# A change to a kernel

A Trainium2 kernel in raw Bass. Each change is traced through the code before it is run; then its result is given, and at the end why.

## The inputs

From the reference program:

~~~python
D_MODEL = 1024
BATCH = 1
SEQ = 256
DEPTH = 2
DEC_BATCH = 8
DEC_SEQ = 1
PAST_LEN = 2048
PAGE_SIZE = 128
N_EVEN = (DEPTH + 1) // 2
N_ODD = DEPTH // 2
GLA_HEADS = 4
GLA_DV = D_MODEL // 2 // GLA_HEADS
GLA_DK = GLA_DV // 2
GLA_KW = GLA_HEADS * GLA_DK
GLA_VW = GLA_HEADS * GLA_DV
GLA_GATE_RANK = 16
GLA_TAU = 16.0
GLA_CHUNK = 16
CONV_CH = D_MODEL // 2
CONV_WIDTH = 31
IN0_SIZES = (GLA_KW, GLA_KW, GLA_VW, GLA_VW, GLA_GATE_RANK, 2 * CONV_CH)
IN0_WIDTH = sum(IN0_SIZES)
MIX0_WIDTH = GLA_VW + CONV_CH
POOL_WINDOWS = (2, 4, 8, 16)
POOL_GROUPS = len(POOL_WINDOWS)
POOL_GC = D_MODEL // POOL_GROUPS
POOL_BUF = max(POOL_WINDOWS) - 1
MOE_GROUPS = 4
MOE_EXPERTS = 4
MOE_TOPK = 2
MOE_FF = 512
ALPHA = (2 * DEPTH) ** 0.25
BETA = (8 * DEPTH) ** -0.25
LN_EPS = 1e-5
kernel_name = "hybrid_gla_conformer_pool_hmoe_step"
~~~

The reference program's inputs, by name, type and shape:

~~~text
x_prompt: float32 [1, 256, 1024]
x_sample: float32 [8, 1, 1024]
state_gla: float32 [1, 8, 4, 64, 128]
state_conv: float32 [1, 8, 30, 512]
state_pool: float32 [1, 8, 15, 1024]
c_prompt: float32 [1, 1024]
c_sample: float32 [8, 1024]
w_ada: float32 [2, 2, 1024, 3072]
b_ada: float32 [2, 2, 3072]
ln_g: float32 [2, 2, 1024]
ln_b: float32 [2, 2, 1024]
w_in_even: float32 [1, 1024, 2576]
w_a2: float32 [1, 16, 256]
b_a: float32 [1, 256]
gla_norm_g: float32 [1, 512]
conv_w: float32 [1, 31, 512]
conv_b: float32 [1, 512]
conv_ln_g: float32 [1, 512]
conv_ln_b: float32 [1, 512]
w_out_even: float32 [1, 1024, 1024]
w_grp_pool: float32 [1, 4, 256, 256]
pool_scale: float32 [1, 1024]
w_out_odd: float32 [1, 1024, 1024]
w_coarse: float32 [2, 1024, 4]
b_coarse: float32 [2, 4]
w_fine: float32 [2, 4, 1024, 4]
b_fine: float32 [2, 4, 4]
w_gate: float32 [2, 4, 4, 1024, 512]
w_up: float32 [2, 4, 4, 1024, 512]
w_down: float32 [2, 4, 4, 512, 1024]
~~~

## The kernel

This version passes the check below. Parts that the changes do not touch are left out, as marked.

~~~python
from contextlib import ExitStack
import numpy as np
import concourse.bass as bass
from concourse import mybir
F32 = mybir.dt.float32
I32 = mybir.dt.int32
BF16 = mybir.dt.bfloat16
ALU = mybir.AluOpType
ACT = mybir.ActivationFunctionType
AX_X = mybir.AxisListType.X
P = 128
D = 1024
KD = D // P
SEQ = 256
NS = 8
T = SEQ + NS
# ... lines 17 to 26 left out
C = 32
MAXCH = EXPERTS + (2 * T) // C + 1
STEPS = (T + C - 1) // C
ALPHA = (2 * 2) ** 0.25
EPS = 1e-5
TAU = 16.0
LEVELS = 7
RAMP = 16
# ... lines 35 to 40 stand in the diff
K_ID, K_ONE, K_TRI = 0, 128, 256
K_MASK = 384
K_SELB = K_MASK + LEVELS * 128
K_TOKENS = K_SELB + NS * DK
K_SLOT = K_TOKENS + SEQ + 4 * NS
K_BASE = K_SLOT + C
# ... lines 47 to 55 left out
K_ALL = K_NONE + EXPERTS
NSLOT = 10
RING = 6
# ... lines 59 to 66 stand in the diff
             (("ada", 14), 3), ((0, 0, 0), 4), ((0, 0, 1), 5), ((0, 1, 2), 8), ((0, 0, 2), 0)]
    plan += [((0, e, i), HOMES[0][(3 * e + i) % NSLOT]) for e in range(2, EXPERTS) for i in range(3)]
    plan += [(("ada", 15), 3), (("ada", 16), 9), (("ada", 17), 4), (("out1", 0), 5), (("out1", 1), 0), (("ada", 18), 1),
# ... lines 70 to 72 left out
    plan += [((1, e, i), HOMES[1][(3 * e + i) % NSLOT]) for e in range(3, EXPERTS) for i in range(3)]
    return plan
PLAN = load_plan()
SLOT = dict(PLAN)
FILL = {n: [s for m, s in PLAN[:i + 1] if len(m) == 2].count(SLOT[n]) for i, (n, _) in enumerate(PLAN)}
ORDER = [n for n, _ in PLAN]
def last_held(name):
    return [n for n in ORDER[:ORDER.index(name)] if SLOT[n] == SLOT[name]][-1:]
def shape_constants():
# ... lines 82 to 91 left out
    for q in range(4):
        k[C * q:C * (q + 1), K_TOKENS + SEQ + NS * q:K_TOKENS + SEQ + NS * (q + 1)] = SEQ + 1 + np.arange(NS)
    k[:, K_TOKENS + SEQ:K_TOKENS + SEQ + 4 * NS][k[:, K_TOKENS + SEQ:K_TOKENS + SEQ + 4 * NS] == 0] = -1.0
    k[:, K_SLOT:K_SLOT + C] = np.arange(C) - C
    k[:, K_BASE:K_BASE + MAXCH + 2] = C * np.arange(MAXCH + 2)
    k[:, K_NCH] = -1.0
    k[:, K_NCH + 1:K_NCH + STEPS] = C * np.arange(1, STEPS)
# ... lines 99 to 101 left out
    for w, win in enumerate(WINDOWS):
        k[:, K_RCNT + RAMP * w:K_RCNT + RAMP * (w + 1)] = win / np.minimum(win, np.arange(RAMP) + 1)
    for b in range(NS):
        k[b, K_SELB + DK * b:K_SELB + DK * (b + 1)] = 1.0
        for j in range(PBUF):
            for w, win in enumerate(WINDOWS):
# ... lines 108 to 116 left out
class Steps:
    def __init__(self, eng, sem):
        self.eng, self.sem, self.value, self.done = eng, sem, {}, []
    def __call__(self, ins, signal=None):
        s = self.sem if signal is None else signal
# ... lines 122 to 125 left out
    def sync(self, back=0):
        if len(self.done) > back:
            self.eng.wait_ge(*self.done[-1 - back])
def build(nc, I, O):
    with ExitStack() as ctx:
        def sb(name, shape, dt=F32):
            return ctx.enter_context(nc.sbuf_tensor(name, shape, dt))
        def sem(name):
            return ctx.enter_context(nc.semaphore(name))
# ... lines 135 to 139 left out
        vec = sb("vec", [P, V_ALL])
# ... lines 141 to 144 left out
        ada = sb("ada", [P, 4, 24, 9])
# ... lines 146 to 175 left out
        hf, t1f, t2f, af = (b[:, :, :].rearrange("p k t -> p (k t)") for b in (h, t1, t2, acc))
# ... lines 177 to 179 left out
        att = t2f[:, 0:HEADS * 3 * P].rearrange("p (h b t) -> p h b t", h=HEADS, b=3)
        kltm = t2f[:, HEADS * (SEQ + P):HEADS * (SEQ + 2 * P)].rearrange("p (a n) -> p a n", a=4)
        vtm = af[:, 0:2 * FF].rearrange("p (a n) -> p a n", a=2)
        vstm = af[:, 2 * FF:3 * FF]
        cs = af[:, 0:2 * D].rearrange("p (a n) -> p a n", a=2)
        conv_prod = part(2 * FF).rearrange("p (a n) -> p a n", a=2)
        wrep = part(FF)
        alr = stat[:, :]
# ... lines 188 to 192 left out
        SHARED = [(c, j) for c in (1, 3) for j in range(TAPS)] + [(2, j) for j in range(TAPS - 4, TAPS)]
        NSHARED = len(SHARED)
        rstd4 = la[:, 0, :]
# ... lines 196 to 202 stand in the diff
        pb = part(KD * PW).rearrange("p (k t) -> p k t", k=KD)
        wgrp = part(4 * 2 * SEQ).rearrange("p (g c n) -> p g c n", g=4, c=2)
        pbuf = con[:, K_MASK:K_MASK + D]
# ... lines 206 to 214 left out
        both = part(2 * TT * C).rearrange("p (i t c) -> p i t c", i=2, t=TT)
        pk = part(TT * C).rearrange("p (t c) -> p t c", t=TT)
        NCH = MAXCH + 1
        hot_r = t1f[:, 0:2 * TT * C].rearrange("p (i t c) -> p i t c", i=2, t=TT)
# ... lines 219 to 247 left out
        rowsA = t2f[:, 0:3 * P].rearrange("p (a n) -> p a n", a=3)
        ident = con[:, K_ID:K_ID + P]
# ... lines 250 to 252 left out
        banks = ctx.enter_context(nc.psum_tensor("bank", [P, 8, 512], F32))
        bank = [banks[:, i, :] for i in range(8)]
        ASIDE = (12, 13, 14, 22, 23)
# ... lines 256 to 261 stand in the diff
        fold = cT[:, 9 * KD:9 * KD + 18].rearrange("p (h w) -> p h w", h=2)
        GFIN, ROUTE = bank[0][:, 0:2 * DV], bank[6][:, 256:512]
        RANKS = bank[0][:, 0:64]
# ... lines 265 to 274 left out
        GROUPS = (3, 0, 1, 2)
        GROUP_TILES = [2 * g + c for g in GROUPS for c in range(2)]
        s_con, s_rows, s_x, s_c, s_small, s_state = map(sem, (
            "constants_in", "vectors_in", "x_in", "c_in", "small_in", "state_in"))
        s_mix1 = sem("mixer1_small_in")
        s_con2 = sem("masks_in")
        s_conv = sem("conv_small_in")
        s_final = sem("final_rows_in_out")
        final_rows = ring[:, 4, 0:2 * D].rearrange("p (i n) -> p i n", i=2)
        FINAL_AFFINE = {n: I[n].rearrange("l s d -> (l s) d")[3:4, :] for n in ("ln_g", "ln_b")}
        XT = [banks[:, 0:2, :], banks[:, 2:4, :], banks[0:NS, 6:8, :]]
        moments = stat[:, 64:76].rearrange("p (h n) -> p h n", h=2)
# ... lines 287 to 296 left out
        unit_in = {i: sem(f"slot_filled{i}") for i in range(NSLOT) if not RING <= i < NSLOT - 1}
        first_in, down_in = ([sem(f"{n}_in{j}") for j in range(4)] for n in ("first_matrix", "down"))
        second_in, second_in2 = ([sem(f"{n}_in{j}") for j in range(3)] for n in ("second_matrix", "second_matrix_rest"))
        s_out = sem("stored")
        act_n, dve_n, pool_n = sem("act_steps"), sem("dve_steps"), sem("pool_steps")
        ev = {}
        def E(name):
            if name not in ev:
                ev[name] = sem(name)
            return ev[name]
        def unit_free(eng, name):
            for n in last_held(name):
                if n[0] == "ada":
                    eng.wait_ge(E("ada_units"), n[1] + 1)
                elif n[0] == "in":
                    eng.wait_ge(E("z_done"), Z_TILES.index((n[1], 3)) + 1)
# ... lines 313 to 319 stand in the diff
            return 4096 * (s + 1) if s < RING else 4096 * (RING + 1) + LATE0 + 4096 * (s - RING) if s < NSLOT - 1 else 0
        def gate_first(l, e):
            return at(SLOT[(l, e, 0)]) < at(SLOT[(l, e, 1)])
        def gate_and_up(l, e):
            a, b = sorted(at(SLOT[(l, e, i)]) for i in range(2))
# ... lines 325 to 329 left out
        def slot(name, m):
            return held(SLOT[name]).rearrange("p (k n) -> p k n", k=m)
        def bcast(ap, shape):
            return ap.broadcast_to(shape)
        w_in = I["w_in_even"][0]
# ... lines 335 to 342 stand in the diff
            if kind == "ada":
                return ada_slice(n)
            if kind == "in":
                a = zcols["q" if n == "qk" else n]
                return ksplit(w_in[:, a:a + FF])
            return ksplit(I["w_out_even" if kind == "out0" else "w_out_odd"][0][:, FF * n:FF * (n + 1)])
        ONCE = {n: sem(n) for n in ("table_ready", "bounds_ready", "hots_ready", "tabs_done", "tabs_copied",
                                 "samples_copied", "samples_turned")}
        M = [{**ONCE, **{n: sem(f"{n}{l}") for n in (
            "pick_half", "picked", "gathered", "chunk_ready", "gu_half", "gu_done", "silu_done", "hid_done", "hid_turned", "down_done", "y_copied", "scat_ready", "scattered")}} for l in range(2)]
        LN_BASE = [0, KD, 2 * KD + 1, 3 * KD + 1]
        VEC_ROWS = []
        for col, t, r0, name in ((0, 0, 0, "b_ada"), (V_LNG, 1, 0, "ln_g"), (V_LNB, 1, 32, "ln_b"),
                                 (V_BA, 1, 64, "b_a"), (V_GN, 1, 66, "gla_norm_g"), (V_CB, 1, 70, "conv_b"),
                                 (V_CLG, 1, 74, "conv_ln_g"), (V_CLB, 1, 78, "conv_ln_b"),
                                 (V_PS, 1, 82, "pool_scale"), (V_CW, 2, 0, "conv_w")):
# ... lines 359 to 365 stand in the diff
            return vec[:, V_LNB + KD * idx + k:V_LNB + KD * idx + k + 1]
# ... lines 367 to 373 stand in the diff
            if k < ACT_TILES:
                eng.wait_ge(E("ln_h"), ACT_TILES * idx + k + 1)
            else:
# ... lines 377 to 379 left out
        def tap(j, c):
            return vec[:, V_CW + j * CC + c:V_CW + j * CC + c + 1]
        ATTENTION = ("v_tr0", "v_tr1", "vs_tr", "hist_done", "o_done", "kl_tr", "conv_rows_tr", "gfin_done", "os_done")
        def attended(name):
            return E("attention_step"), ATTENTION.index(name) + 1
        block = ctx.enter_context(nc.Block())
        @block.sync
        def _(sp):
            sp.dma_start(cs[0:1, 0, :], I["c_prompt"]).then_inc(s_c, 16)
            sp.dma_start(cs[1:9, 0, :], I["c_sample"]).then_inc(s_c, 16)
# ... lines 390 to 395 stand in the diff
                return w.rearrange("(p k) n -> p k n", p=P)
            def fill_expert(l, e, i):
                if i == 0:
                    sp.dma_start(slot((l, e, i), KD), expert_unit(l, i, e)).then_inc(first_in[e % 4], 16)
                elif i == 1:
                    for half in range(2):
                        fill_half(l, e, half)
                else:
                    sp.dma_start(slot((l, e, i), KF), expert_unit(l, i, e)).then_inc(down_in[e % 4], 16)
            def fill_half(l, e, half):
                ks = slice(KD // 2 * half, KD // 2 * (half + 1))
                sp.dma_start(slot((l, e, 1), KD)[:, ks, :], expert_unit(l, 1, e)[:, ks, :])\
                    .then_inc((second_in, second_in2)[half][e % 3], 16)
            def through(l, e):
                return sp.value_load(tab[l][0:1, e + 1:e + 2], min_val=1, max_val=MAXCH)
            def fill_rest(l):
                sp.wait_ge(M[l]["table_ready"], l + 1)
                for e in range(3, EXPERTS):
                    chunks = through(l, e - 3)
                    for half in range(2):
                        sp.wait_ge(M[l][("gu_half", "gu_done")[half]], chunks)
                        fill_half(l, e, half)
                    fill_expert(l, e, 2)
                    sp.wait_ge(M[l]["down_done"], chunks)
# ... lines 420 to 426 stand in the diff
                if name == ("ada", 5):
                    for l in range(2):
                        sp.dma_start(wr[:, l, :, 0:4], I["w_coarse"][l].rearrange("(k p) n -> p k n", p=P))\
                            .then_inc(s_mix1, 16)
                        for g in range(4):
                            sp.dma_start(wr[:, l, :, 4 + 4 * g:8 + 4 * g],
                                           I["w_fine"][l, g].rearrange("(k p) n -> p k n", p=P)).then_inc(s_mix1, 16)
                        sp.dma_start(br[0:4, l:l + 1], I["b_coarse"][l:l + 1, :].rearrange("l n -> n l")).then_inc(s_mix1, 16)
                        sp.dma_start(br[4:20, l:l + 1], I["b_fine"][l:l + 1].rearrange("l g e -> (g e) l"))\
# ... lines 436 to 497 left out
            for i, n in enumerate(("ln_g", "ln_b")):
                sp.dma_start(final_rows[:, i, :], FINAL_AFFINE[n].broadcast_to([P, D])).then_inc(s_final, 16)
# ... lines 500 to 503 left out
            for n, (a, b) in enumerate(FINAL_PARTS):
# ... lines 505 to 507 left out
        def _(pe):
            mm, tr = nc.tensor.matmul, nc.tensor.transpose
            pending = []
            def keep_warm(n, b):
                for _ in range(n):
                    mm(bank[b][:, 0:2 * P], ident, con[:, 0:2 * P], start=True, stop=True)
            def ada_unit(i, columns=True):
                if i == 0:
                    pe.wait_ge(E("cT_ready"), 1)
                if i >= 1:
                    pe.wait_ge(E("ada_rows_copied"), i)
                unit_ready(pe, ("ada", i))
                w = slot(("ada", i), KD)
                for k in range(KD):
                    for hf in range(2):
                        r = 64 * (k % 2) + 32 * hf
                        last = mm(ada_rows_bank(i)[r:r + 32, 0:2 * P], cT[:, 9 * k:9 * k + 32], w[:, k, 2 * P * hf:2 * P * (hf + 1)],
                                  start=(k < 2), stop=(k >= KD - 2), tile_position=(0, r))
                last.then_inc(E("ada_units"), 1)
                if columns:
                    ada_columns()
                pending.append(i)
            def ada_columns():
# ... lines 531 to 537 stand in the diff
                pe.wait_ge(E("ada_rows_copied"), i + 1)
                for b in range(2):
                    o = ada_bank(i)[:, 36 * n:36 * (n + 1)].rearrange("p (h b w) -> p b h w", h=2, b=2)[:, b]
                    last = mm(o, ada_rows[:, i % 2, P * b:P * (b + 1)], fold, start=True, stop=True)
                last.then_inc(E("ada_tr"), 1)
            def column_sums(name, src, dst):
                n = len(src)
                for i in range(n):
                    last = mm(dst, ones, src[i], start=(i == 0), stop=(i == n - 1))
                last.then_inc(E(name), 1)
            def partial_sums(dst, src, tiles, first):
                for q, m in enumerate(tiles):
                    last = mm(dst[C * q:C * (q + 1), :], ones[:, 0:C], src[:, m, :], start=first is not False, stop=not first,
                              tile_position=(0, C * q))
# ... lines 552 to 555 left out
            def layer_norm_sum(idx, half):
                pe.wait_ge(E("ln_r"), LN_BASE[idx] + 4 * half + 4)
                last = partial_sums(MEAN_PART[idx], t1, range(4 * half, 4 * half + 4), not half)
                if half:
                    last.then_inc(E("ln_part_done"), 1)
            def layer_norm_sum_x(idx):
                keep_warm(3, 7)
                for half in range(2):
                    pe.wait_ge(E("ln_r"), LN_BASE[idx] + 4 * half + 5)
                    last = partial_sums(MEAN_PART[idx], x, range(4 * half, 4 * half + 4), not half)
# ... lines 566 to 568 left out
            def layer_norm_var(idx):
                for half in range(2):
                    pe.wait_ge(E("ln_sq"), 4 * idx + 2 * half + 2)
                    last = partial_sums(VAR_PART[idx], t2, range(4 * half, 4 * half + 4), not half)
# ... lines 573 to 575 left out
            def token_major(use, src):
                for t in range(TT):
                    n = min(P, T - t * P)
                    for hf in range(2):
                        b = bank[2 * t + hf]
                        for m in range(4):
                            last = tr(b[0:n, P * m:P * (m + 1)], src[:, 4 * hf + m, t * P:t * P + n], ident)
                        last.then_inc(E("tm_tr"), 1)
            def token_major_out():
                def turn_x(t, k):
                    n = min(P, T - t * P)
                    return tr(XT[t][:, k // 4, P * (k % 4):P * (k % 4 + 1)], x[:, k, t * P:t * P + n], ident)
# ... lines 588 to 630 left out
            def moe(l):
# ... lines 632 to 649 left out
                def gate_up(wgu, ks):
                    for k in ks:
                        for q in range(4):
                            cols = wgu[:, :, FF * k + P * q:FF * k + P * (q + 1)]
                            last = mm(GU[C * q:C * (q + 1), :].rearrange("p (a n) -> p a n", a=2),
                                      hgc[:, C * k:C * (k + 1)], cols, start=(k == 0), stop=(k == KD - 1),
                                      tile_position=(0, C * q))
                    return last
                def down(wd):
                    for q in range(4):
                        for dq in range(4):
                            last = mm(Y[C * dq:C * (dq + 1), :], hidt[:, C * q:C * (q + 1)],
                                      wd[:, q, 2 * P * dq:2 * P * (dq + 1)], start=(q == 0), stop=(q == 3),
                                      tile_position=(0, C * dq))
# ... lines 664 to 672 left out
                def sample_sums(final=False):
                    for q in range(4):
                        last = mm(SAMPLES[C * q:C * (q + 1), :], sct[:, SEQ:], ysb[:, DK * q:DK * (q + 1)], start=False, stop=final,
                                  tile_position=(0, C * q))
                    return last
                def scatter(final=False):
                    for b in range(2):
                        for dq in range(4):
                            r = slice(C * dq, C * (dq + 1))
                            last = mm(SUM[2 * dq + b], ysb[r, P * b:P * (b + 1)], sct[r, 0:SEQ], start=False, stop=final and b == 1,
                                      tile_position=(C * dq, 0))
# ... lines 684 to 701 left out
                def expert(e, lo, hi):
                    wgu, wd = gate_and_up(l, e), slot((l, e, 2), KF)
                    with pe.Fori(lo, hi) as g:
# ... lines 705 to 716 left out
                        pe.wait_ge(E("ada_copied"), (5, 9)[l])
# ... lines 718 to 730 left out
                tr(SAMPLES_T, smp, ident).then_inc(m["samples_turned"], 1)
            pe.wait_ge(s_con, 16)
            pe.wait_ge(E("silu_c"), 1)
# ... lines 734 to 745 stand in the diff
                    pe.wait_ge(E("x_copied"), k - 3)
                for t in range(TT):
# ... lines 748 to 759 stand in the diff
                if Z_BANK[i] in Z_BANK[:i]:
                    z_free(pe, max(j for j in range(i) if Z_BANK[j] == Z_BANK[i]))
                if name == "alr":
# ... lines 763 to 772 stand in the diff
                    w = slot(("in", name), KD)
                    for k in range(KD):
                        last = mm(o[:, 0:T], w[:, k, P * n:P * (n + 1)], h[:, k, :],
                                  start=(k == 0), stop=(k == KD - 1))
                last.then_inc(E("z_done"), 1)
            def level(s):
# ... lines 779 to 781 left out
                qs, ks = (q_, k_) if s == 0 else (qt[:, :, SEQ * (s % 2):SEQ * (s % 2 + 1)],
                                                 kt[:, :, SEQ * (s % 2):SEQ * (s % 2 + 1)])
                n = 2 if s <= LEVELS else 1
                for hd in range(HEADS):
                    o, r = bank[2 * (s % 2) + hd % 2], slice(DK * (hd % 2), DK * (hd % 2 + 1))
                    for tt in range(n):
                        tq = tt if s <= LEVELS else 1
                        c0 = P * (n * (hd // 2) + tt)
                        last = mm(o[:, c0:c0 + P], ks[r, hd // 2, P * tt:P * (tt + 1)],
# ... lines 791 to 800 left out
            pe.wait_ge(E("z_copied_a"), Z_BY[:19].count("a"))
            for tt in range(2):
                for hd in range(HEADS):
                    last = tr(bank[2 + tt][:, P * hd:P * (hd + 1)], v_[:, hd, P * tt:P * (tt + 1)], ident)
                last.then_inc(E("attention_step"), 1)
            for hd in range(HEADS):
                last = tr(bank[7][0:NS, P * hd:P * (hd + 1)], v_[:, hd, SEQ:T], ident)
# ... lines 808 to 917 left out
            pe.wait_ge(s_mix1, 16 * N_ROUTE)
# ... lines 919 to 943 left out
            ada_unit(16)
# ... lines 945 to 947 left out
            for k in range(KD):
                last = tr(bank[k // 4][0:PBUF + NS, P * (k % 4):P * (k % 4 + 1)], h[:, k, SEQ - PBUF:T], ident)
            last.then_inc(E("pool_rows_tr"), 1)
            ada_unit(17)
            pe.wait_ge(s_conv, 112)
            for i, m in enumerate(GROUP_TILES):
# ... lines 954 to 961 left out
            ada_columns()
# ... lines 963 to 966 left out
            ada_unit(20)
            layer_norm_var(2)
            ada_columns()
            layer_norm_spread(2)
            ada_unit(21)
            ada_columns()
            keep_warm(5, 7)
# ... lines 974 to 977 left out
            ada_unit(22)
            ranks(1)
            pe.wait_ge(E("tm_a"), 2 * TT + 3)
            ada_unit(23)
            ada_columns()
            keep_warm(3, 6)
# ... lines 984 to 986 left out
        def _(act):
            fn = nc.scalar.activation
            A = Steps(act, act_n)
            def copy(dst, src, signal=None, scale=1.0):
                return A(fn(dst, src, ACT.Copy, scale=scale), signal)
            def ada_unit(i):
                act.wait_ge(E("ada_units"), i + 1)
                if i >= 2:
                    act.wait_ge(E("ada_tr"), i - 1)
                copy(ada_rows[:, i % 2, :], ada_rows_bank(i)[:, 0:2 * P], E("ada_rows_copied"))
# ... lines 997 to 1018 stand in the diff
                    copy(k_[:, n - 2, :], b[:, 0:T], E("z_copied_a"))
                elif name == "ug":
                    A(fn(sg[:, n, :], b[:, 0:T], ACT.Sigmoid), E("z_copied_a"))
                elif name == "v":
                    copy(v_[:, n, :], b[:, 0:T], E("z_copied_a"))
                elif name == "g":
                    z_free(act, Z_TILES.index(("ua", n)))
                    A(fn(sg[:, n, :], b[:, 0:T], ACT.Sigmoid))
                    A(fn(g_[:, n, :], b[:, 0:T], ACT.Identity, scale=vec[:, V_GN + n:V_GN + n + 1]), E("z_copied_a"))
            def level_exp(s):
                act.wait_ge(E("level_diff"), s)
                A(fn(dE[:, 2 * SEQ * (s % 2):2 * SEQ * (s % 2 + 1)], dE[:, 2 * SEQ * (s % 2):2 * SEQ * (s % 2 + 1)],
# ... lines 1031 to 1034 left out
            A(fn(la2, la2, ACT.Exp, scale=-1.0))
            A.sync()
            A(fn(la2, la2, ACT.Ln, bias=onef[:, 0:1]), E("decay_act"))
# ... lines 1038 to 1040 left out
            A(fn(asmp, la[:, :, SEQ:T], ACT.Exp), E("decay_act"))
            def taps(n0, n1):
                for n in range(n0, n1):
                    c, j = SHARED[n]
                    if n == 2 * TAPS:
                        A(fn(extra, glu[:, c, j:j + SEQ], ACT.Identity, scale=tap(j, c)), E("tapped"))
                        continue
                    if j == 0:
                        act.wait_ge(E("z_copied_d"), 3 + c)
                        A(fn(t1[:, 4 + c, 0:SEQ], glu[:, c, 0:SEQ], ACT.Identity, scale=tap(0, c),
                             bias=vec[:, V_CB + c:V_CB + c + 1]), E("tapped"))
                        continue
                    if n >= TAPPED:
                        act.wait_ge(E("tap_added"), n - TAPPED + 1)
                    A(fn(tapped[n % TAPPED], glu[:, c, j:j + SEQ], ACT.Identity, scale=tap(j, c)), E("tapped"))
# ... lines 1056 to 1067 left out
            for tt in range(2):
                act.wait_ge(*attended(f"v_tr{tt}"))
                copy(vtm[:, tt, :], bank[2 + tt][:, :], E("vtm_copied"))
            act.wait_ge(*attended("vs_tr"))
            copy(vstm[0:NS, :], bank[7][0:NS, :], E("vs_copied"))
# ... lines 1073 to 1158 left out
            def moe(l):
# ... lines 1160 to 1162 left out
                with act.Fori(0, total) as g:
                    g1 = act.snap(g + 1)
                    act.wait_ge(m["gu_done"], g1)
                    fn(silu, GU[:, 0:P], ACT.Silu).then_inc(m["silu_done"], 1)
                    act.wait_ge(m["down_done"], g1)
                    act.wait_ge(m["scattered"], g1)
                    fn(ysb, Y, ACT.Copy).then_inc(m["y_copied"], 1)
            def route(l, units):
# ... lines 1171 to 1178 left out
                for i in units:
                    ada_unit(i)
            warm_up(ACT.Sqrt)
            layer_norm(0, (9, 10))
            ada_unit(11)
# ... lines 1184 to 1188 left out
            for i in range(2):
                copy(prow[0:PBUF + NS, 512 * i:512 * (i + 1)], bank[i][0:PBUF + NS, :], E("prow_copied"))
            for i, m in enumerate(GROUP_TILES):
                act.wait_ge(E("grp_done"), i + 1)
                A(fn(t2[:, m, :], bank[4 + i % 4][:, 0:T], ACT.Identity, scale=vec[:, V_PS + m:V_PS + m + 1]),
                  E("grp_copied"))
            ada_unit(18)
            ada_unit(19)
# ... lines 1197 to 1201 left out
            def half_of_second(hf):
                act.wait_ge(E("tm_tr"), 4 * TT + 2 * hf + 2)
                A(fn(final_w[:, hf],
                     XT[1][:, hf, :].rearrange("p (a t) -> p a t", a=2), ACT.Copy, accum_out=half_sum[:, hf:hf + 1]))
                A.sync()
            half_of_second(0)
            A(fn(half_mean, half_sum[:, 0:1], ACT.Copy, scale=-1.0 / D))
            act.wait_ge(E("ln_c"), 4 * 3 + 1)
            A(fn(sample_sq, sample_c, ACT.Square), E("ln_sq"))
            half_of_second(1)
            A(fn(minus_mean, half_sum[:, 1:2], ACT.Identity, scale=-1.0 / D, bias=half_mean), E("final_std"))
            act.wait_ge(E("final_moments"), 1)
            A(fn(final_rstd[:, 0:1], mean_var[:, 1:2], ACT.Sqrt, bias=epsb[:, 0:1]), E("final_std"))
            act.wait_ge(E("final_moments"), 2)
            A(fn(sample_rstd, sample_var, ACT.Sqrt, scale=1.0 / D, bias=epsb[:, 0:1]), E("ln_std"))
            act.wait_ge(E("final_std"), 2)
            A(fn(final_w, XT[1].rearrange("p h (a t) -> p h a t", a=2), ACT.Square, bias=minus_mean, accum_out=square_sum))
            A.sync()
            A(fn(final_rstd[:, 1:2], square_sum, ACT.Sqrt, scale=1.0 / D, bias=epsb[:, 0:1]), E("final_std"))
            act.wait_ge(E("tm_tr"), 4 * TT + 5)
            A(fn(outb[0:NS, 2, :].rearrange("p (a n) -> p a n", a=2), XT[2], ACT.Copy), E("final_std"))
        @block.vector
        def _(dve):
            v = nc.vector
            S = Steps(dve, dve_n)
            def tt(out, a, b, op, signal=None):
                return S(v.tensor_tensor(out, a, b, op), signal)
            def ts(out, a, s1, s2, op0, op1, signal=None):
                return S(v.tensor_scalar(out, a, s1, s2, op0, op1), signal)
            def stt(out, a, s, b, op0, op1, signal=None):
# ... lines 1232 to 1237 stand in the diff
            S(v.memset(glu[:, :, 0:HIST], 0.0))
            dve.wait_ge(s_c, 32)
            dve.wait_ge(E("c_sig"), 1)
            tt(cs[0:9, 0, :], cs[0:9, 0, :], cs[0:9, 1, :], ALU.mult, E("silu_c"))
            dve.wait_ge(E("opening_tr"), 1)
            dve.wait_ge(s_con, 16)
            S(v.memset(cT[:, 9 * KD:], 0.0))
            S.sync()
# ... lines 1246 to 1252 stand in the diff
                one_op(ln_scaled[:, i, :], vec[:, c0:c0 + 3 * KD], ALPHA, ALU.mult)
            def ada_copy(s, first):
                _, n0, n1 = next(p for p in PIECES if p[:2] == (s, first))
                dve.wait_ge(E("ada_tr"), ADA_UNITS * s + n1)
                S.sync()
                src = ada_bank(ADA_UNITS * s + n0)
                n0, n1 = 4 * n0, 4 * n1
                tt(ada[:, s, n0:n1, :], src[:, 9 * n0:9 * n1].rearrange("p (n w) -> p n w", w=9),
                   vec[:, 24 * s + n0:24 * s + n1].unsqueeze(2).broadcast_to([P, n1 - n0, 9]), ALU.add, E("ada_copied"))
                S.sync()
                if n1 == 4 * ADA_UNITS:
                    one_op(ada[:, s, 2 * KD:, :], ada[:, s, 2 * KD:, :], 1.0, ALU.add)
                elif n1 == 4 * ADA_FRONT:
                    ts(ada[:, s, KD:2 * KD, :], ada[:, s, KD:2 * KD, :], 1.0, 1.0 / ALPHA, ALU.add, ALU.mult)
            def fold_norm(s):
                g, b = (ln_scaled[:, i, KD * (s - 1):KD * s].unsqueeze(2).broadcast_to([P, KD, 9]) for i in range(2))
                shift, scale, spare = (ada[:, s, KD * i:KD * (i + 1), :] for i in range(3))
                S.sync()
                tt(spare, scale, b, ALU.mult)
# ... lines 1272 to 1283 stand in the diff
                S.sync()
                for m in range(KD):
                    dve.wait_ge(E(name + "_done"), m + 1)
                    src = bank[b0 + m % 4][:, 0:T]
                    tt(stat[:, NS * m:NS * (m + 1)], src[:, SEQ:T], ada[:, s, 2 * KD + m, 1:9], ALU.mult)
                    stt(t1[:, m, 0:SEQ], src[:, 0:SEQ], ada[:, s, 2 * KD + m, 0:1], x[:, m, 0:SEQ], ALU.mult, ALU.add,
# ... lines 1290 to 1298 left out
            def layer_norm(idx):
                dve.wait_ge(E("ln_sum"), idx + 1)
                for p in range(4):
                    stt(t1[:, 2 * p:2 * p + 2, :], LN_SUM[idx].unsqueeze(1).broadcast_to([P, 2, T]), -1.0 / (C * D),
                        (t1, x)[idx % 2][:, 2 * p:2 * p + 2, :], ALU.mult, ALU.add, E("ln_c"))
                def modulation():
                    ada_copy(idx + 1, 3 if idx == 1 else 0)
# ... lines 1306 to 1311 left out
                for p in range(4):
                    if idx == 2 and p == 2:
                        modulation()
                    tt(t1[:, 2 * p:2 * p + 2, :], t1[:, 2 * p:2 * p + 2, :],
                       stat[:, :].unsqueeze(1).broadcast_to([P, 2, T]), ALU.mult, E("ln_n"))
# ... lines 1317 to 1321 left out
                for k in range(ACT_TILES, KD):
                    ts(h[:, k, 0:SEQ], t1[:, k, 0:SEQ], ada[:, s, KD + k, 0:1], ada[:, s, k, 0:1], ALU.mult, ALU.add,
                       E("ln_h_last"))
                if idx == 1:
                    return
# ... lines 1327 to 1335 stand in the diff
            S.sync()
            one_op(la2, la, -1.0, ALU.mult)
            S.sync()
# ... lines 1339 to 1344 left out
            for a in range(2):
                S(v.tensor_tensor_scan(bcum[:, SEQ * a:SEQ * (a + 1)], con[:, K_ONE:K_ONE + 1].broadcast_to([P, SEQ]),
                                       la[:, a, 0:SEQ], 0.0, ALU.mult, ALU.add))
            dve.wait_ge(E("z_copied_a"), 5)
            S(v.memset(epsb[:, :], EPS), E("level_qk"))
            def gated(n):
                i = Z_TILES.index(("ua", n))
                dve.wait_ge(E("z_done"), i + 1)
                dve.wait_ge(E("z_copied_a"), Z_BY[:i].count("a"))
                tt(glu[:, n, HIST:HIST + T], bank[Z_BANK[i]][:, 0:T], sg[:, n, :], ALU.mult, E("z_copied_d"))
            def level_diff(s):
# ... lines 1356 to 1360 left out
                ref = bb[:, :, 0, b2 - 1:b2].broadcast_to([P, m, b2])
                tt(dd[:, :, 1, :], bb[:, :, 1, :], ref, ALU.subtract)
                tt(dd[:, :, 0, :], ref, bb[:, :, 0, :], ALU.subtract, E("level_diff"))
            def level_qk(s):
# ... lines 1365 to 1368 left out
                c = slice(SEQ * (s % 2), SEQ * (s % 2 + 1))
                tt(qt[:, :, c], q_[:, :, 0:SEQ], ex, ALU.mult)
                tt(kt[:, :, c], k_[:, :, 0:SEQ], ex, ALU.mult, E("level_qk"))
            def level_copy(s):
                dve.wait_ge(E("level_done"), s + 1)
                S.sync()
                for r in range(2):
                    sig = E("level_copied") if r else None
                    if s == LEVELS + 1:
                        S(v.tensor_copy(att[:, r:4:2, 2, :], bank[r][:, 0:2 * P].rearrange("p (a t) -> p a t", a=2)),
                          sig)
                        continue
                    o = bank[2 * (s % 2) + r][:, :].rearrange("p (a b t) -> p a b t", a=2, b=2)
                    m0 = K_MASK + P * (s - 1) if s else K_ID
                    mk = con[:, m0:m0 + P].unsqueeze(1).unsqueeze(1).broadcast_to([P, 2, 2, P])
# ... lines 1384 to 1484 left out
            def final_norm():
# ... lines 1486 to 1493 left out
                halves = lambda ap: ap.rearrange("p (a n) -> p a n", a=2)
# ... lines 1495 to 1624 left out
            def moe(l):
# ... lines 1626 to 1653 left out
                for i in range(KD):
                    if i == 4:
                        dve.wait_ge(m["samples_turned"], l + 1)
                        for hf in range(2):
                            r = slice(DK * hf, DK * (hf + 1))
# ... lines 1659 to 1663 left out
                    if l and i == KD - 2:
# ... lines 1665 to 1667 left out
                        stt(sample_c, sample_sum.unsqueeze(1).broadcast_to([P, KD, NS]), -1.0 / D, x[:, :, SEQ:T],
# ... lines 1669 to 1678 left out
            for n, g in enumerate(GROUPS):
                c, w = slice(2 * g, 2 * g + 2), WINDOWS[g]
# ... lines 1681 to 1683 left out
                src, dst = pb, pa
                for i in range(1, g + 1):
                    S.sync()
                    tt(dst[:, c, 16:PW], src[:, c, 16:PW], src[:, c, 16 - 2 ** i:PW - 2 ** i], ALU.add)
                    src, dst = dst, src
                S.sync()
                rc = con[:, K_RCNT + RAMP * g:K_RCNT + RAMP * (g + 1)].unsqueeze(1).broadcast_to([P, 2, RAMP])
                tt(src[:, c, 16:16 + RAMP], src[:, c, 16:16 + RAMP], rc, ALU.mult)
                dve.wait_ge(E("x_copied"), KD + 2 * n + 2)
                S.sync()
                stt(t1[:, c, 0:SEQ], src[:, c, 16:PW], 1.0 / w, h[:, c, 0:SEQ], ALU.mult, ALU.subtract)
                stt(t1[:, c, SEQ:T], psmp[:, c, :], 1.0 / w, h[:, c, SEQ:T], ALU.mult, ALU.subtract, E("pooled"))
            ada_copy(2, 4)
# ... lines 1697 to 1703 left out
        def _(pool):
            v = nc.gpsimd
            B = Steps(pool, pool_n)
            def store(dst, src):
# ... lines 1708 to 1716 stand in the diff
                pool.dma_start(st4[:, :, a, :], I["state_gla"][0, :, 2 * a:2 * a + 2].rearrange("b h k v -> (h k) b v"))\
                    .then_inc(s_state, 16)
            for i in range(2):
                pool.dma_start(conv_prod[0:4 * HIST, i, :],
                               I["state_conv"][0, 4 * i:4 * i + 4].rearrange("b j c -> (b j) c")).then_inc(s_conv, 16)
            for i in range(4):
                pool.dma_start(wrep[HIST * i:HIST * (i + 1), :], I["conv_w"][0, 0:HIST, :]).then_inc(s_conv, 16)
# ... lines 1724 to 1727 left out
            for n in range(NSHARED):
# ... lines 1729 to 1732 left out
                if j == 0 or n == 2 * TAPS:
                    pool.nop().then_inc(E("tap_added"), 1)
                    continue
# ... lines 1736 to 1741 left out
            store(O[6][0, :, 0:HIST - 1, :], I["state_conv"][0, :, 1:HIST, :])
            store(O[7][0, :, 0:PBUF - 1, :], I["state_pool"][0, :, 1:PBUF, :])
# ... lines 1744 to 1754 left out
            pool.dma_start(pbuf[0:NS * PBUF, :], I["state_pool"][0].rearrange("b j d -> (b j) d")).then_inc(s_state, 16)
            def moe(l):
# ... lines 1757 to 1760 left out
                def picks(g, g1):
                    v.tensor_tensor(flat, all_r, all_b[:, :, bass.ds(g, 1)].broadcast_to([P, 2 * TT, C]), ALU.mult)\
# ... lines 1763 to 1790 left out
            pool.dma_start(wgrp, I["w_grp_pool"][0].rearrange("g (c p) n -> p g c n", p=P)).then_inc(s_conv, 16)
# ... lines 1792 to 1819 left out
~~~

## The check

Each version is built for the chip and then run in the instruction-level simulator with its race detector on. The run must end, and the outputs must be finite and agree with the reference within bounds. A version can fail by a data race, a semaphore race, a deadlock, NaN or inf, wrong values, a read of memory that it has not written, or a refusal by the build. The simulator fills memory that was never written with NaN and refuses most reads of bytes that still belong to an earlier tile.

## Change 1, to the kernel above

~~~diff
--- before.py
+++ after.py
@@ -35,6 +35,7 @@
 NONE = 8192.0
 FAR = 1e30
 ADA_UNITS, ADA_FRONT = 6, 4
+FRONT_UNITS = (0, 2, 1, 3, 4, 5)
 PIECES = [(0, 0, 4), (0, 4, 6), (1, 0, 4), (1, 4, 6), (2, 0, 3), (2, 3, 4), (2, 4, 6), (3, 0, 4), (3, 4, 6)]
 V_LNG, V_LNB, V_BA, V_GN, V_CB, V_CLG, V_CLB, V_PS, V_CW = 96, 128, 160, 162, 166, 170, 174, 178, 186
 V_ALL = V_CW + TAPS * CC
@@ -59,8 +60,8 @@
 LATE0 = 3200
 HOMES = [[4, 5, 0, 6, 7, 8, 1, 2, 3, 9], [6, 7, 8, 1, 5, 0, 3, 9, 4, 2]]
 def load_plan():
-    plan = [(("ada", i), i) for i in range(4)]
-    plan += [(("in", n), s) for n, s in (("qk", 4), ("ug", 5), ("ua", 0), ("v", 1), ("g", 2))]
+    plan = [(("ada", 0), 0), (("ada", 1), 1), (("in", "qk"), 4), (("ada", 2), 2), (("ada", 3), 3)]
+    plan += [(("in", n), s) for n, s in ( ("ug", 5), ("ua", 0), ("v", 1), ("g", 2))]
     plan += [(("ada", 4), 3), (("ada", 5), 4), (("out0", 0), 5), (("out0", 1), 0)]
     plan += [(("ada", 6 + i), s) for i, s in enumerate((1, 2, 3, 4))]
     plan += [(("ada", 12), 1), ((0, 1, 0), 6), (("ada", 13), 2), (("ada", 10), 5), (("ada", 11), 0), ((0, 1, 1), 7),
@@ -196,7 +197,7 @@
         extra = bcum[:, 0:SEQ]
         ysmp = part(CC * NS).rearrange("p (c b) -> p c b", c=CC)
         wa2 = t2f[:, 1536:1536 + SEQ]
-        walr = t2f[:, 1536 + SEQ:1536 + SEQ + KD * 16].rearrange("p (k n) -> p k n", k=KD)
+        walr = t2f[:, 1536 + SEQ:1536 + SEQ + KD * C].rearrange("p (k n) -> p k n", k=KD)
         state = htm[:, 0:2, :].rearrange("p a (b n) -> p (a b) n", n=2 * DV)
         PW = 16 + SEQ
         pa = part(KD * PW, 0).rearrange("p (k t) -> p k t", k=KD)
@@ -256,6 +257,8 @@
         def ada_bank(i):
             if i in ASIDE:
                 return bank[7][:, 2 * P:]
+            if i in (2, 3):
+                return bank[5]
             return bank[7 if i < 2 * ADA_UNITS else 3]
         def ada_rows_bank(i):
             return bank[6 if i <= 2 * ADA_UNITS or i == 22 else 2]
@@ -313,7 +316,7 @@
                 else:
                     eng.wait_ge(E(n[0] + "_done"), 4 * (n[1] + 1))
         def unit_ready(pe, name):
-            pe.wait_ge(unit_in[SLOT[name]], 16 * FILL[name])
+            pe.wait_ge(unit_in[SLOT[name]], 16 * (FILL[name] + (SLOT[name] == SLOT[("in", "qk")])))
         def held(s):
             return ring[:, s, :] if s < RING else late[:, s - RING, :] if s < NSLOT - 1 else spare
         def at(s):
@@ -335,8 +338,11 @@
         zcols = {"q": 0, "k": 256, "v": 512, "g": 1024, "alr": 1536, "ua": 1552, "ug": 2064}
         def ksplit(ap):
             return ap.rearrange("(k p) n -> p k n", p=P)
+        def ada_place(i):
+            s, n = divmod(i, ADA_UNITS)
+            return s, n if s else FRONT_UNITS[n]
         def ada_slice(i):
-            s, n = divmod(i, ADA_UNITS)
+            s, n = ada_place(i)
             return ksplit(I["w_ada"][s // 2, s % 2][:, FF * n:FF * (n + 1)])
         def unit_source(name):
             kind, n = name
@@ -359,7 +365,7 @@
             a = I[name]
             lead = " ".join("abc"[:len(a.shape) - 1])
             VEC_ROWS.append((col, r0, t, a.rearrange(f"{lead} (n p) -> ({lead} n) p", p=P)))
-        N_ROWS, N_SMALL, N_ROUTE = len(VEC_ROWS), 2, 14
+        N_ROWS, N_SMALL, N_ROUTE = len(VEC_ROWS), 5, 14
         def ln_gain(idx, k):
             return vec[:, V_LNG + KD * idx + k:V_LNG + KD * idx + k + 1]
         def ln_bias(idx, k):
@@ -367,7 +373,7 @@
         Z_UNITS = ("qk", "ug", "ua", "v", "g")
         Z_TILES = ([("alr", 0), ("qk", 0), ("la", 0), ("la", 1)] + [("qk", n) for n in range(1, 4)]
                    + [(nm, n) for n in range(4) for nm in ("ug", "ua")] + [(nm, n) for nm in ("v", "g") for n in range(4)])
-        Z_BANK = [0, 1, 2, 3, 4, 5, 0] + [4 + i % 2 for i in range(16)]
+        Z_BANK = [0, 1, 4, 5, 2, 3, 7] + [4 + i % 2 for i in range(16)]
         Z_BY = ["d" if nm in ("la", "ua") else "a" for nm, _ in Z_TILES]
         Z_COUNT = {w: Z_BY.count(w) for w in "ad"}
         def h_ready(eng, idx, k):
@@ -390,6 +396,10 @@
             sp.dma_start(con[:, 0:K_MASK], I["shape_constants"][:, 0:K_MASK]).then_inc(s_con, 16)
             def fill(name):
                 sp.dma_start(slot(name, KD), unit_source(name)).then_inc(unit_in[SLOT[name]], 16)
+            def fill_qk(half):
+                ks = slice(KD // 2 * half, KD // 2 * (half + 1))
+                sp.dma_start(slot(("in", "qk"), KD)[:, ks, :], unit_source(("in", "qk"))[:, ks, :])\
+                    .then_inc(unit_in[SLOT[("in", "qk")]], 16)
             def expert_unit(l, i, e):
                 name = ("w_gate", "w_up", "w_down")[i if i == 2 or gate_first(l, e) else 1 - i]
                 w = I[name][l, e % 4, e // 4]
@@ -420,7 +430,12 @@
                     if e < EXPERTS - 1:
                         fill_expert(l, e + 1, 0)
             for name in ORDER[:ORDER.index(("ada", 12)) + 1]:
+                if name == ("in", "qk"):
+                    fill_qk(0)
+                    continue
                 if name == ("in", "ug"):
+                    fill_qk(1)
+                if name == ("in", "v"):
                     sp.dma_start(con[:, K_MASK:], I["shape_constants"][:, K_MASK:]).then_inc(s_con2, 16)
                 if name == ("out0", 1):
                     fill_expert(0, 3, 0)
@@ -531,7 +546,7 @@
                 if not pending:
                     return
                 i = pending.pop(0)
-                s, n = divmod(i, ADA_UNITS)
+                s, n = ada_place(i)
                 taken = [p[:2] for p in PIECES].index((s, n)) if (s, n) in [p[:2] for p in PIECES] else 0
                 if taken:
                     pe.wait_ge(E("ada_copied"), taken)
@@ -734,12 +749,6 @@
             for k in range(KD):
                 last = tr(bank[5][:, 9 * k:9 * k + 9], cs[0:9, 0, P * k:P * (k + 1)], ident[0:9, 0:9])
             last.then_inc(E("opening_tr"), 1)
-            ada_unit(0)
-            pe.wait_ge(s_rows, 16 * N_ROWS)
-            for i, n in enumerate((96, 90, 124)):
-                o = (0, 96, 186)[i]
-                last = tr(bank[4][:, o:o + n], rowsA[0:n, i, :], ident[0:n, 0:n])
-            last.then_inc(E("opening_tr"), 1)
             pe.wait_ge(s_x, 32)
             for k in range(KD):
                 if k >= 4:
@@ -748,12 +757,30 @@
                     n = min(P, T - t * P)
                     last = tr(bank[k % 4][:, t * P:t * P + n], htm[0:n, t, P * k:P * (k + 1)], ident[0:n, 0:n])
                 last.then_inc(E("opening_tr"), 1)
-            for i in range(1, ADA_FRONT):
-                if i == ADA_FRONT - 1:
-                    keep_warm(6, 5)
-                ada_unit(i)
+            ada_unit(0)
+            pe.wait_ge(s_rows, 16 * N_ROWS)
+            for i, n in enumerate((96, 90, 124)):
+                o = (0, 96, 186)[i]
+                last = tr(bank[4][:, o:o + n], rowsA[0:n, i, :], ident[0:n, 0:n])
+            last.then_inc(E("opening_tr"), 1)
+            keep_warm(6, 3)
+            ada_unit(1)
             ada_columns()
-            keep_warm(3, 5)
+            keep_warm(3, 3)
+            def qk_half(n, half):
+                o, w = bank[Z_BANK[Z_TILES.index(("qk", n))]], slot(("in", "qk"), KD)
+                for k in range(KD // 2 * half, KD // 2 * (half + 1)):
+                    pe.wait_ge(E("h0_ready"), k + 1)
+                    last = mm(o[:, 0:T], w[:, k, P * n:P * (n + 1)], h[:, k, :], start=(k == 0), stop=(k == KD - 1))
+                return last
+            pe.wait_ge(unit_in[SLOT[("in", "qk")]], 16)
+            for n in range(4):
+                if n == 2:
+                    ada_unit(2, False)
+                qk_half(n, 0)
+            ada_unit(3)
+            ada_columns()
+            keep_warm(3, 0)
             def z_tile(i):
                 name, n = Z_TILES[i]
                 o = bank[Z_BANK[i]]
@@ -763,10 +790,16 @@
                     pe.wait_ge(s_small, 16 * N_SMALL)
                     for k in range(KD):
                         pe.wait_ge(E("h0_ready"), k + 1)
-                        last = mm(o[0:16, 0:T], walr[:, k, :], h[:, k, :], start=(k == 0), stop=(k == KD - 1))
+                        r = C * (k % 4)
+                        last = mm(o[r:r + C, 0:T], walr[:, k, :], h[:, k, :], start=(k < 4), stop=(k >= 4),
+                                  tile_position=(0, r))
                 elif name == "la":
                     z_free(pe, 0)
-                    last = mm(o[:, 0:T], wa2[0:16, P * n:P * (n + 1)], alr[0:16, :], start=True, stop=True)
+                    last = mm(o[:, 0:T], wa2[:, P * n:P * (n + 1)], alr, start=True, stop=True)
+                elif name == "qk":
+                    if n == 0:
+                        unit_ready(pe, ("in", name))
+                    last = qk_half(n, 1)
                 else:
                     if n == 0:
                         unit_ready(pe, ("in", name))
@@ -997,22 +1030,21 @@
             act.dma_start(htm[:, 0:2, :], I["x_prompt"][0].rearrange("(t p) d -> p t d", p=P)).then_inc(s_x, 16)
             act.wait_ge(s_c, 32)
             A(fn(cs[0:9, 1, :], cs[0:9, 0, :], ACT.Sigmoid), E("c_sig"))
-            act.wait_ge(E("htm_zeroed"), 1)
+            act.wait_ge(E("htm_zeroed"), 2)
             act.dma_start(htm[0:NS, 2, :], I["x_sample"][:, 0, :]).then_inc(s_x, 16)
             for _, r, c, src in VEC_ROWS:
                 act.dma_start(rowsA[r:r + src.shape[0], c, :], src).then_inc(s_rows, 16)
-            ada_unit(0)
             for k in range(KD):
-                act.wait_ge(E("opening_tr"), k + 3)
+                act.wait_ge(E("opening_tr"), k + 2)
                 copy(x[:, k, :], bank[k % 4][:, 0:T], E("x_copied"), scale=ALPHA)
-            for i in range(1, ADA_FRONT):
+            for i in range(ADA_FRONT):
                 ada_unit(i)
             def z_tile(i):
                 name, n = Z_TILES[i]
                 act.wait_ge(E("z_done"), i + 1)
                 b = bank[Z_BANK[i]]
                 if name == "alr":
-                    copy(alr[0:16, :], b[0:16, 0:T], E("z_copied_a"))
+                    copy(alr, b[:, 0:T], E("z_copied_a"))
                 elif name == "qk" and n < 2:
                     copy(q_[:, n, :], b[:, 0:T], E("z_copied_a"), scale=DK ** -0.5)
                 elif name == "qk":
@@ -1232,6 +1264,7 @@
                 return S(v.scalar_tensor_tensor(out=out, in0=a, scalar=s, in1=b, op0=op0, op1=op1), signal)
             def one_op(out, a, s1, op, signal=None):
                 return S(v.tensor_scalar(out, a, s1, None, op), signal)
+            S(v.memset(t2f[:, 1536:1536 + SEQ + KD * C], 0.0), E("htm_zeroed"))
             S(v.memset(htm[:, 2, :], 0.0), E("htm_zeroed"))
             S(v.memset(onef[:, :], 1.0))
             S(v.memset(epsb[:, :], EPS))
@@ -1246,7 +1279,7 @@
             both = ident.rearrange("p (k h w) -> p k h w", k=2, h=2)[:, :, :, 0:9]
             tt(fold, both[:, 0], both[:, 1], ALU.add)
             S(v.tensor_copy(cT[:, 0:9 * KD], bank[5][:, 0:9 * KD]), E("cT_ready"))
-            dve.wait_ge(E("opening_tr"), 2)
+            dve.wait_ge(E("opening_tr"), KD + 2)
             S(v.tensor_copy(vec[:, :], bank[4][:, 0:V_ALL]))
             S.sync()
             for i, c0 in enumerate((V_LNG, V_LNB)):
@@ -1272,12 +1305,24 @@
                 tt(scale, scale, g, ALU.mult)
                 S.sync()
                 tt(shift, shift, spare, ALU.add, E("modulation"))
-            def modulate0():
-                S.sync()
-                tt(h[:, :, SEQ:T], x[:, :, SEQ:T], ada[:, 0, KD:2 * KD, 1:9], ALU.mult)
-                S.sync()
-                tt(h[:, :, SEQ:T], h[:, :, SEQ:T], ada[:, 0, 0:KD, 1:9], ALU.add)
-                for k in range(KD):
+            def modulate0(half):
+                m = KD // 2
+                halves = lambda ap: ap.rearrange("p (a h n) w -> p a h n w", a=2, h=2)[:, :, half]
+                dve.wait_ge(E("ada_tr"), 2 * half + 2)
+                S.sync()
+                src = ada_bank(2 * half)[:, 0:18 * KD].rearrange("p (n w) -> p n w", w=9)
+                tt(halves(ada[:, 0, 0:2 * KD, :]), halves(src),
+                   halves(vec[:, 0:2 * KD].unsqueeze(2).broadcast_to([P, 2 * KD, 9])), ALU.add, E("ada_copied") if half else None)
+                ks = slice(m * half, m * (half + 1))
+                scale = ada[:, 0, KD + m * half:KD + m * (half + 1), :]
+                S.sync()
+                ts(scale, scale, 1.0, 1.0 / ALPHA, ALU.add, ALU.mult)
+                dve.wait_ge(E("x_copied"), KD)
+                S.sync()
+                tt(h[:, ks, SEQ:T], x[:, ks, SEQ:T], scale[:, :, 1:9], ALU.mult)
+                S.sync()
+                tt(h[:, ks, SEQ:T], h[:, ks, SEQ:T], ada[:, 0, ks, 1:9], ALU.add)
+                for k in range(m * half, m * (half + 1)):
                     ts(h[:, k, 0:SEQ], x[:, k, 0:SEQ], ada[:, 0, KD + k, 0:1], ada[:, 0, k, 0:1], ALU.mult, ALU.add,
                        E("h0_ready"))
             def projected(name, s, b0):
@@ -1327,9 +1372,8 @@
                 for k in range(KD):
                     ts(x[:, k, :], t1[:, k, :], ln_scaled[:, 0, KD * idx + k:KD * idx + k + 1],
                        ln_scaled[:, 1, KD * idx + k:KD * idx + k + 1], ALU.mult, ALU.add)
-            ada_copy(0, 0)
-            dve.wait_ge(E("x_copied"), KD)
-            modulate0()
+            for half in range(2):
+                modulate0(half)
             for n in range(2):
                 dve.wait_ge(E("z_done"), 3 + n)
                 one_op(la[:, n, :], bank[Z_BANK[2 + n]][:, 0:T], vec[:, V_BA + n:V_BA + n + 1], ALU.add, E("z_copied_d"))
@@ -1708,9 +1752,11 @@
                 stores[0] += 1
                 pool.dma_start(dst, src).then_inc(s_out, 16)
             stores = [0]
-            pool.dma_start(walr, w_in[:, zcols["alr"]:zcols["alr"] + 16].rearrange("(k p) n -> p k n", p=P))\
+            pool.wait_ge(E("htm_zeroed"), 1)
+            pool.dma_start(walr[:, :, 0:16], w_in[:, zcols["alr"]:zcols["alr"] + 16].rearrange("(k p) n -> p k n", p=P))\
                 .then_inc(s_small, 16)
-            pool.dma_start(wa2[0:16, :], I["w_a2"][0]).then_inc(s_small, 16)
+            for q in range(4):
+                pool.dma_start(wa2[C * q:C * q + 16, :], I["w_a2"][0]).then_inc(s_small, 16)
             pool.wait_ge(E("h0_ready"), KD)
             st4 = state.rearrange("p b (a n) -> p b a n", a=2)
             for a in range(2):
~~~

### Trace

1. Inventory, in diff order.
- FRONT_UNITS permutes the column blocks of the first six ada units.
- load_plan moves ("in","qk") (slot 4) between ada 1 and ada 2.
- walr grows from KD*16 to KD*32 columns of t2f.
- ada_bank(2) and ada_bank(3) become bank 5.
- unit_ready adds one extra 16 for slot 4.
- ada_place is added. N_SMALL goes from 2 to 5.
- Z_BANK for the first seven tiles becomes 0,1,4,5,2,3,7.
- SP gains fill_qk(0) and fill_qk(1); the mask load moves to "v".
- PE: the x transposes move ahead of ada_unit(0), keep_warm moves from bank 5 to banks 3 and 0, and qk_half splits the k loop. alr runs in four column tiles, and la contracts over 128 rows.
- ACT: the opening_tr thresholds become k+2, ada_unit(0) moves after the x copies, and htm_zeroed is awaited at 2.
- DVE: a t2f memset is added, the wait for rows becomes opening_tr KD+2, and modulate0 runs in halves.
- Pool: waits htm_zeroed 1, then issues one walr load and four wa2 loads.

2. Ada permutation. Units 0 and 1 take blocks 0 and 2, so they fill tiles 0-3 and 8-11 in bank 7. Units 2 and 3 take blocks 1 and 3, tiles 4-7 and 12-15 in bank 5. modulate0(0) waits ada_tr 2 and its rearrange "a h n" with half 0 picks tiles 0-3 and 8-11. Half 1 waits ada_tr 4 and picks 4-7 and 12-15. On PE, unit(0) leaves pending [0], unit(1) pops 0, ada_columns pops 1, unit(2, False) appends 2, unit(3) pops 2, and ada_columns pops 3. ada_tr therefore reaches 2 and 4 where needed. ada_copied rises once, after half 1, which matches taken = 1 for place (0,4).

3. alr and la. walr ends at 1536+256+256 = 2048, inside t2's 8*264 = 2112 columns, and rowsA uses only 0:384. The DVE memset signals htm_zeroed 1, and Pool waits for it before loading. Columns 16-31 of each walr k block stay zero. Tiles k and k+4 accumulate in quadrant k%4 with start at k<4. The Trainium skill's PSUM page says that first_mm clears only the quadrants written, so the four groups do not disturb each other. All 128 alr rows are written by the ACT copy, and wa2 has its four 16-row copies with zeros between, so the la matmul sums the four partials. The small loads number 1+4 = 5 = N_SMALL.

4. opening_tr counts. The cT transposes give 1. x tiles k = 0..7 give 2..9. The rows give 10. ACT waits k+2, which is 2 for k = 0, 5 for k = 3 and 9 for k = 7. DVE waits KD+2 = 10 for vec. All agree. The cycle check also closes: cT_ready needs only the first count, and the x transposes wait x_copied k-3, which ACT can supply because its ada_unit(0) now follows them.

5. Banks in the opening. x tile k goes to bank k%4. "if k >= 4: pe.wait_ge(E("x_copied"), k - 3)" gives, at k = 7, x_copied 4, which covers the read of tile 3 in bank 3. Tile 7 is then written to bank 3. Its reader is ACT's "copy(x[:, k, :], bank[k % 4][:, 0:T], ...)" after opening_tr 9.
What stands between that read and the next PE write of bank 3? PE's next lines are ada_unit(0), the rows transposes into bank 4, then "keep_warm(6, 3)", which runs mm(bank[3][:, 0:2*P], ..., start=True). Columns 0:256 overlap tile 7's columns 0:264.

6. Waits of PE on that stretch. ada_unit(0) waits cT_ready 1, which DVE raises after opening_tr 1, long before x tile 7. For i = 0 there is no ada_rows_copied wait. unit_ready(("ada",0)) is a DMA count. No column call pops anything. Next comes s_rows, 16*N_ROWS. Those DMAs are issued by ACT before its copy loop, so they say nothing about the x copies. No x_copied wait above 4 has been passed. The first PE wait that covers tile 7's copy is ada_rows_copied 1 inside ada_unit(1), after keep_warm(6, 3). The removed code warmed bank 5, which no x copy reads.
So ACT's read of bank 3 and PE's write of bank 3 are unordered. This is a data race, and the memory page also makes simultaneous use of one bank and quadrant by TensorE and ScalarE a collision. A late ACT would copy identity products into x tile 7.

7. The later keep_warm(3, 3) follows ada_unit(1), hence ada_rows_copied 1 and all x copies; it is ordered. keep_warm(3, 0) likewise. qk_half writes banks 1, 2, 3 and 7 after h0_ready 1, which DVE raises after reading bank 7 in modulate0(0) and after x_copied 8. Bank 5's columns for units 2 and 3 come after the cT copy. The la tile in bank 5 comes after h0_ready 8, past DVE's read there.

8. Bank 7 now holds qk tile 3 until ACT copies it, and ada 4's columns (from 144) share it. The place of ada_unit(4) is left out, so nothing is claimed.

9. The split qk load. SP issues fill_qk(0), ada 2, ada 3, fill_qk(1), with no wait between; both halves raise unit_in[4]. PE does "pe.wait_ge(unit_in[SLOT[("in", "qk")]], 16)" for the first half. Can other increments meet 16? The DMA page says that two DMAs in flight on one semaphore can fill the count between them, and that completion is not FIFO on a queue. So 16 may consist of parts of both halves: a second fault, a semaphore race. The expert halves use separate semaphores second_in and second_in2; this split does not. The full wait of 32 in unit_ready is sound, and ada 5 later waits 48.

10. Weighing. Two faults stand on printed lines. The bank 3 race comes first in PE's program, before ada_unit(1), and exists in the ordering of every schedule. The shared-count wait comes after it, and the second half is queued behind two more units, so it shows later. The forecast is a data race on bank 3 between keep_warm(6, 3) and ACT's copy of x tile 7; the semaphore race is the runner-up.

Verdict before the run: it fails with a data race (chance of passing: 6 in 100).

### Result

The version failed with a data race.

~~~text
PsumBankConflict: PSUM bank conflict (core 0): PE WRITE(bank) and the earlier Activation READ(bank) both use PSUM bank 3, partitions 0-31, and nothing orders them: the earlier instruction is Activation instruction #21 and engine PE is only synchronized with Activation instructions through #17.
Prior Instruction I-5620 : ACT Activation wait:S[opening_tr]>=9 out=[dt.float32@x_set+1848:[[2112, 128], [1, 264]]] in=[dt.float32@bank_set+1536:[[4096, 128], [1, 264]], 0, 1.4142135623730951, 0] func=ActivationFunctionType.Copy  update:S[x_copied]++1
Current Instruction I-693 :  PE Matmult out=[dt.float32@bank_set+1536:[[4096, 128], [1, 256]]] in=[dt.float32@con_set:[[2301, 128], [1, 256]], dt.float32@con_set:[[2301, 128], [1, 128]]] start_tensor_calc=True stop_tensor_calc=True tile_size=(128, 128) tile_position=(0, 0) 
~~~

## Trying a fix

Steps 5 and 6 found it: the PE write is `keep_warm(6, 3)`, and Activation #21, waiting `opening_tr>=9`, is the copy of x tile 7; #17 is tile 3. Bank 5, already released by `cT_ready`, removes the conflict. Step 9's shared qk count is mended too.

~~~diff
--- before.py
+++ after.py
@@ -317,5 +317,5 @@
                     eng.wait_ge(E(n[0] + "_done"), 4 * (n[1] + 1))
         def unit_ready(pe, name):
-            pe.wait_ge(unit_in[SLOT[name]], 16 * (FILL[name] + (SLOT[name] == SLOT[("in", "qk")])))
+            pe.wait_ge(unit_in[SLOT[name]], 16 * (FILL[name] + (SLOT[name] == NSLOT - 1)))
         def held(s):
             return ring[:, s, :] if s < RING else late[:, s - RING, :] if s < NSLOT - 1 else spare
@@ -400,5 +400,5 @@
                 ks = slice(KD // 2 * half, KD // 2 * (half + 1))
                 sp.dma_start(slot(("in", "qk"), KD)[:, ks, :], unit_source(("in", "qk"))[:, ks, :])\
-                    .then_inc(unit_in[SLOT[("in", "qk")]], 16)
+                    .then_inc(unit_in[(NSLOT - 1, SLOT[("in", "qk")])[half]], 16)
             def expert_unit(l, i, e):
                 name = ("w_gate", "w_up", "w_down")[i if i == 2 or gate_first(l, e) else 1 - i]
@@ -764,5 +764,5 @@
                 last = tr(bank[4][:, o:o + n], rowsA[0:n, i, :], ident[0:n, 0:n])
             last.then_inc(E("opening_tr"), 1)
-            keep_warm(6, 3)
+            keep_warm(6, 5)
             ada_unit(1)
             ada_columns()
@@ -774,5 +774,5 @@
                     last = mm(o[:, 0:T], w[:, k, P * n:P * (n + 1)], h[:, k, :], start=(k == 0), stop=(k == KD - 1))
                 return last
-            pe.wait_ge(unit_in[SLOT[("in", "qk")]], 16)
+            pe.wait_ge(unit_in[NSLOT - 1], 16)
             for n in range(4):
                 if n == 2:
~~~

Bank 5's only earlier reader, the cT copy, precedes `cT_ready`, which PE awaits in `ada_unit(0)`. The first qk half now counts on `unit_in[9]`, which ada 16 raises only long after that wait, so no new semaphore is needed; slot 9 carries the extra 16, and slot 4 counts 16 and 32. The risks are a left-out use of `unit_in[9]` and ada 4 sharing bank 7 with qk tile 3. Chance of passing: 82 in 100.

The patched version passed the check.

The run confirms the two mends together; no run tested either hunk alone, and the patched version was not run on a chip. The patch cures the bank 3 race and gives each qk half its own count. It adds no PE wait and keeps the reorder and the split load. That nothing but `unit_ready` and the new wait reads `unit_in[9]`, and that only ada 16 and ada 21 raise it besides, ordered after the new wait, rests partly on left-out lines.

## Why change 1 failed

The deciding rule comes from the message and the Trainium skill's PSUM page: accesses by different engines must be ordered per bank and quadrant, whichever columns they touch. By that page, an overlap on a chip raises `PSUM_COLLISION`, and the ACT read may return wrong data. Not run on a chip.

Before the change, two things protected these lines. `keep_warm(6, 5)` wrote a bank that no x copy reads. It also came after `ada_unit(2)`, whose wait for `ada_rows_copied` 2 is met only by the ACT copy of `ada_unit(1)`, which follows all x copies in ACT's program. The change took away both: it named bank 3 and put the warming before any wait that covers the last x copy.

The trace in hindsight. Steps 5 and 6 decided it, and they hold.

Step 9's fault is mended in the patched version: `fill_qk(0)` raises `unit_in[9]`, and slot 4's count is left to the second half and later units. The failing run stopped at bank 3, so no run showed that semaphore race. Its claim of no wait between the fills leans partly on unprinted lines of the fill loop, and its 48 for ada 5 becomes 32 after the patch.

Step 8 left bank 7 open because the place of `ada_unit(4)` is not printed. The patched version leaves that layout alone and its run reports nothing, which eases the doubt for the checker only.

To carry over. When a PE write, filler matmuls included, moves to another bank or another place in the program, check that a wait PE has already passed, directly or through other engines, orders it after the last read of that bank's quadrants by another engine.
